# A change to a kernel

A Trainium2 kernel in raw Bass for eight cores. Each change is traced through the code before it is run; then its result is given, and at the end why.

## The reference

~~~python
import math
import jax, jax.numpy as jnp
from jax import lax
import numpy as np
D_MODEL = 1024
BATCH = 16
SEQ = 2048
DEPTH = 1
DEC_BATCH = 8
DEC_SEQ = 2048
PAST_LEN = 128
N_HEADS = 8
HEAD_DIM = 64
V_HEAD_DIM = 2 * HEAD_DIM
QK_WIDTH = 2 * N_HEADS * HEAD_DIM
V_WIDTH = N_HEADS * V_HEAD_DIM
N_FOURIER_GROUPS = 4
FOURIER_GROUP = 128
FOURIER_WIDTH = N_FOURIER_GROUPS * FOURIER_GROUP
IN_WIDTH = 2 * QK_WIDTH + V_WIDTH + FOURIER_WIDTH
N_BRANCHES = 2
D_FF = 4 * D_MODEL
ROPE_THETA = 10000.0
Q_BLOCK = 128
EPS = 1e-6
LAMBDA_STD = 0.1
kernel_name = "gated_diffattn_fnet_encoder"
def rmsnorm(x, g):
    xf = x.astype(jnp.float32)
    y = xf * lax.rsqrt(jnp.mean(xf * xf, axis=-1, keepdims=True) + EPS)
    return (y * g.astype(jnp.float32)).astype(x.dtype)
def rope(x):
    S, Dh = x.shape[2], x.shape[3]
    half = Dh // 2
    freqs = ROPE_THETA ** (-jnp.arange(half, dtype=jnp.float32) * 2.0 / Dh)
    ang = jnp.arange(S, dtype=jnp.float32)[:, None] * freqs[None, :]
    cos, sin = jnp.cos(ang), jnp.sin(ang)
    xf = x.astype(jnp.float32)
    x1, x2 = xf[..., :half], xf[..., half:]
    out = jnp.concatenate([x1 * cos - x2 * sin, x2 * cos + x1 * sin], axis=-1)
    return out.astype(x.dtype)
def diff_attention(q, k, v, lam):
    B, H2, S, Dh = q.shape
    nb = S // Q_BLOCK
    qb = q.reshape(B, H2, nb, Q_BLOCK, Dh).transpose(2, 0, 1, 3, 4)
    scale = Dh ** -0.5
    def block(qblk):
        s = jnp.einsum('bhqd,bhkd->bhqk', qblk, k, preferred_element_type=jnp.float32) * scale
        p = jax.nn.softmax(s, axis=-1).reshape(B, N_HEADS, 2, Q_BLOCK, S)
        a = p[:, :, 0] - lam * p[:, :, 1]
        return jnp.einsum('bhqk,bhkd->bhqd', a.astype(v.dtype), v)
    o = lax.map(block, qb)
    return o.transpose(1, 2, 0, 3, 4).reshape(B, N_HEADS, S, V_HEAD_DIM)
def encoder_layer(x, lambda_init, g_mix, w_in, g_q, g_k, lam_q1, lam_k1, lam_q2, lam_k2,
                  g_sub, w_attn_br, w_four_br, w_gate, b_gate, w_out, g_mlp, w_up, w_down):
    B, S, _ = x.shape
    h = rmsnorm(x, g_mix)
    proj = h @ w_in
    q, k, v, f = jnp.split(proj, [QK_WIDTH, 2 * QK_WIDTH, 2 * QK_WIDTH + V_WIDTH], axis=-1)
    q = rmsnorm(q.reshape(B, S, 2 * N_HEADS, HEAD_DIM), g_q).transpose(0, 2, 1, 3)
    k = rmsnorm(k.reshape(B, S, 2 * N_HEADS, HEAD_DIM), g_k).transpose(0, 2, 1, 3)
    q, k = rope(q), rope(k)
    v = v.reshape(B, S, N_HEADS, V_HEAD_DIM).transpose(0, 2, 1, 3)
    lam = (jnp.exp(jnp.sum(lam_q1.astype(jnp.float32) * lam_k1.astype(jnp.float32)))
           - jnp.exp(jnp.sum(lam_q2.astype(jnp.float32) * lam_k2.astype(jnp.float32)))
           + lambda_init)
    o = diff_attention(q, k, v, lam)
    o = rmsnorm(o, g_sub) * (1.0 - lambda_init)
    o = o.transpose(0, 2, 1, 3).reshape(B, S, V_WIDTH)
    attn_out = o @ w_attn_br
    fg = f.reshape(B, S, N_FOURIER_GROUPS, FOURIER_GROUP).astype(jnp.float32)
    fr = jnp.real(jnp.fft.fft2(fg, axes=(1, 3), norm='ortho')).astype(x.dtype)
    four_out = fr.reshape(B, S, FOURIER_WIDTH) @ w_four_br
    gates = jax.nn.sigmoid((h @ w_gate + b_gate).astype(jnp.float32)).astype(x.dtype)
    gates = gates.reshape(B, S, N_BRANCHES, D_MODEL)
    mixed = gates[:, :, 0] * attn_out + gates[:, :, 1] * four_out
    x = x + mixed @ w_out
    h2 = rmsnorm(x, g_mlp)
    u = jnp.square(jax.nn.relu(h2 @ w_up))
    return x + u @ w_down
def setup_inputs(seed: int = 0) -> dict:
    key = jax.random.key(seed)
    ks = jax.random.split(key, 20)
    f32 = jnp.float32
    def nrm(k, shape, scale):
        return jax.random.normal(k, shape, f32) * scale
    def gain(k, shape):
        return 1.0 + 0.02 * jax.random.normal(k, shape, f32)
    L = DEPTH
    return {
        "x_prompt": jax.random.normal(ks[0], (BATCH, SEQ, D_MODEL), f32),
        "x_sample": jax.random.normal(ks[1], (DEC_BATCH, DEC_SEQ, D_MODEL), f32),
        "g_mix": gain(ks[2], (L, D_MODEL)),
        "w_in": nrm(ks[3], (L, D_MODEL, IN_WIDTH), D_MODEL ** -0.5),
        "g_q": gain(ks[4], (L, HEAD_DIM)),
        "g_k": gain(ks[5], (L, HEAD_DIM)),
        "lam_q1": nrm(ks[6], (L, HEAD_DIM), LAMBDA_STD),
        "lam_k1": nrm(ks[7], (L, HEAD_DIM), LAMBDA_STD),
        "lam_q2": nrm(ks[8], (L, HEAD_DIM), LAMBDA_STD),
        "lam_k2": nrm(ks[9], (L, HEAD_DIM), LAMBDA_STD),
        "g_sub": gain(ks[10], (L, V_HEAD_DIM)),
        "w_attn_br": nrm(ks[11], (L, V_WIDTH, D_MODEL), V_WIDTH ** -0.5),
        "w_four_br": nrm(ks[12], (L, FOURIER_WIDTH, D_MODEL), FOURIER_WIDTH ** -0.5),
        "w_gate": nrm(ks[13], (L, D_MODEL, N_BRANCHES * D_MODEL), D_MODEL ** -0.5),
        "b_gate": nrm(ks[14], (L, N_BRANCHES * D_MODEL), 0.02),
        "w_out": nrm(ks[15], (L, D_MODEL, D_MODEL), D_MODEL ** -0.5),
        "g_mlp": gain(ks[16], (L, D_MODEL)),
        "w_up": nrm(ks[17], (L, D_MODEL, D_FF), D_MODEL ** -0.5),
        "w_down": nrm(ks[18], (L, D_FF, D_MODEL), D_FF ** -0.5),
    }
def reference(x_prompt, x_sample, g_mix, w_in, g_q, g_k, lam_q1, lam_k1, lam_q2, lam_k2,
              g_sub, w_attn_br, w_four_br, w_gate, b_gate, w_out, g_mlp, w_up, w_down):
    yp, ys = x_prompt, x_sample
    for l in range(DEPTH):
        lambda_init = 0.8 - 0.6 * math.exp(-0.3 * l)
        params = (g_mix[l], w_in[l], g_q[l], g_k[l], lam_q1[l], lam_k1[l], lam_q2[l], lam_k2[l],
                  g_sub[l], w_attn_br[l], w_four_br[l], w_gate[l], b_gate[l], w_out[l],
                  g_mlp[l], w_up[l], w_down[l])
        yp = encoder_layer(yp, lambda_init, *params)
        ys = encoder_layer(ys, lambda_init, *params)
    return (yp, ys)
~~~

## The kernel

This version passes the check below. Parts that the changes do not touch are left out, as marked.

~~~python
import math
from contextlib import ExitStack
import numpy as np
import ml_dtypes
import concourse.bass as bass
import concourse.mybir as mybir
from concourse.bass_utils import run_bass_kernel_spmd
F32 = mybir.dt.float32
BF16 = mybir.dt.bfloat16
AF = mybir.ActivationFunctionType
ALU = mybir.AluOpType
AX = mybir.AxisListType
N_CORES = 8
SEQ = 2048
DM = 1024
NSEQ_CORE = 3
NT = SEQ // 128
NTC = SEQ // 512
EPS = 1e-6
LAMBDA_INIT = 0.8 - 0.6 * math.exp(-0.3 * 0)
ENGS = ("pe", "act", "dve", "pool", "sp")
EMBED_WAIT = True
SEM_LAT = 0.12
DMA_LAT = 1.8
DMA_BW = 0.36e6
TABLE_US = 1.3
# ... lines 27 to 54 left out
class Instr:
    __slots__ = ("eng", "fn", "deps", "is_dma", "sem", "target", "signal", "dur", "stream", "idx", "nbytes", "table", "succ", "npred", "ready", "end", "tag", "t0", "t1", "acc", "st", "why", "desc")
    def __init__(self, eng, fn, is_dma=False):
        self.eng = eng
        self.fn = fn
# ... lines 60 to 64 left out
        self.dur = 0.1
        self.stream = 0
        self.idx = 0
        self.nbytes = 0
        self.table = 0
# ... lines 70 to 78 left out
class Prog:
    def __init__(self, nc, stack):
        self.nc = nc
        self.stack = stack
# ... lines 83 to 89 left out
        for e in ("pe", "act", "dve", "pool"):
            self.eng_sem[e] = stack.enter_context(nc.semaphore("ms_" + e))
        self.dma_sems = {}
        self.slot_last = {}
    def _track(self, ins, reads, writes):
        deps = ins.deps
        for r in reads:
# ... lines 97 to 117 left out
        self.all.append(ins)
    def op(self, eng, fn, reads=(), writes=(), dur=0.1, table=0):
        ins = Instr(eng, fn)
        ins.dur = dur
        ins.table = table
        self._track(ins, reads, writes)
        return ins
    def dma(self, eng, fn, slot, reads=(), writes=(), nbytes=0, dur=0.5, after=()):
        ins = Instr(eng, fn, is_dma=True)
        ins.dur = dur
        ins.nbytes = nbytes
        if slot not in self.dma_sems:
            sem = self.stack.enter_context(self.nc.semaphore("dq%d" % len(self.dma_sems)))
            self.dma_sems[slot] = [sem, 0]
        ent = self.dma_sems[slot]
        ent[1] += 16
        ins.sem, ins.target = ent[0], ent[1]
        last = self.slot_last.get(slot)
        if last is not None:
            ins.deps.append((last, 1))
        self.slot_last[slot] = ins
        for a in after:
            ins.deps.append((a, 0))
        self._track(ins, reads, writes)
        return ins
    @staticmethod
    def _needed(ins, dep, kind):
        if dep.is_dma:
            return True
        if dep.eng == ins.eng and not ins.is_dma:
            return ins.eng != "pe"
        return True
# ... lines 150 to 160 left out
        table = [0]
        dma_free = [0.0]
        def prio(ins):
            if ins.eng == "pe":
                return (0 if ins.stream == 1 else 1, ins.idx)
            if ins.eng == "sp":
                return (0 if ins.nbytes < 0 else 1, ins.idx if ins.stream == 0 else ins.idx)
            return (0 if ins.stream == 0 else 1, ins.idx)
# ... lines 169 to 268 left out
CELL = 256
WN = 66560
NSLOT = 6
def wvc(lo, n):
    return [("w", c) for c in range(lo // CELL, (lo + n + CELL - 1) // CELL)]
def build_program(nseq, debug=False):
    nc = bass.Bass("TRN2", target_bir_lowering=False)
    def din(name, shape, dt):
        return nc.dram_tensor(name, list(shape), dt, kind="ExternalInput").ap()
    def dscr(name, shape, dt):
        return nc.dram_tensor(name, list(shape), dt, kind="Internal").ap()
# ... lines 280 to 287 left out
    vecs_d = din("vecs", [128, 20], F32)
    gbc_d = din("gbc", [2, 128, 1024], F32)
    gqk_d = din("gqk", [128, 4, 64], F32)
    lams_d = din("lams", [128, 4, 64], F32)
    cmat_d = din("cmat", [128, 3, 128], BF16)
    rope_d = din("rope", [128, 2, 16, 64], F32)
    dft_d = din("dft", [2, 2, 128, 8, 512], BF16)
    zodd_d = din("zodd", [128, 520], BF16)
    y_d = nc.dram_tensor("y", [nseq * SEQ, DM], F32, kind="ExternalOutput").ap()
# ... lines 297 to 300 left out
    wb_up = dscr("wb_up", [8, 128, 4096], BF16)
    wb_down = dscr("wb_down", [8, 128, 4096], BF16)
    rt_d = dscr("rt", [16, 128, 256], F32)
    h_d = dscr("h", [nseq, 128, 8, SEQ], BF16)
    q_d = dscr("q", [nseq, 8, 128, SEQ], BF16)
    k_d = dscr("k", [nseq, 8, 128, SEQ], BF16)
# ... lines 307 to 309 left out
    with ExitStack() as st:
        P = Prog(nc, st)
        def sb(name, shape, dt):
            return st.enter_context(nc.sbuf_tensor("sb_" + name, list(shape), dt))
        pall = st.enter_context(nc.psum_tensor("pall", [128, 8, 512], F32))
        cmat = sb("cmat", [128, 3, 128], BF16)
        zodd = sb("zodd", [128, 520], BF16)
        vecs = sb("vecs", [128, 20], F32)
        sm = sb("sm", [128, 96], F32)
# ... lines 319 to 322 left out
        p1 = [sb("p1%d" % i, [128, SEQ], BF16) for i in range(2)]
        aT = [sb("aT%d" % i, [128, 2, SEQ], BF16) for i in range(3)]
        osb = sb("osb", [128, 512], F32)
        osq = sb("osq", [128, 512], BF16)
        ors = sb("ors", [128, 512], F32)
        oout = [sb("oout%d" % i, [128, 512], BF16) for i in range(2)]
        wr = sb("wr", [128, WN], BF16)
        onesm, ccm, nscm = [cmat[:, i, :] for i in range(3)]
        bg, gsub = vecs[:, 0:16], vecs[:, 16:17]
        epsc = sm[:, 0:1]
        neglam = sm[:, 1:2]
        gsub8 = sm[:, 2:3]
        def wvb(lo, n):
            return wr[:, lo:lo + n]
        def wvf(lo, n):
            return wr[:, lo:lo + n].bitcast(F32)
        def bank(i):
            return pall[:, i, :]
        def bres(i):
            return ("bank", i)
        def MM(out, lhsT, rhs, start, stop, reads, writes, n=512):
            P.op("pe", lambda e: e.matmul(out, lhsT=lhsT, rhs=rhs, start=start, stop=stop), reads, writes, dur=max(0.08, (n / 2.4 + 4) / 960.0))
        def ACT(out, in_, func, reads, writes, n, bias=None, scale=None, accum_out=None):
            kw = {}
            if bias is not None:
                kw["bias"] = bias
            if scale is not None:
                kw["scale"] = scale
            if accum_out is not None:
                kw["accum_out"] = accum_out
            tb = 2 if func == AF.Sigmoid else (1 if func in (AF.Exp, AF.Ln) else 0)
            r_ = P.op("act", lambda e: e.activation(out=out, in_=in_, func=func, **kw), reads, writes,
                      dur=(n + 205) / 1200.0 + (0.1 if accum_out is not None else 0.0), table=tb)
            r_.acc = accum_out is not None
            return r_
        def TT(out, in0, in1, op, reads, writes, n, fast=1, eng="dve"):
            return P.op(eng, lambda e: e.tensor_tensor(out=out, in0=in0, in1=in1, op=op), reads, writes, dur=(n / fast + 150) / 960.0)
        def STT(out, in0, scalar, in1, op0, op1, reads, writes, n):
            return P.op("dve", lambda e: e.scalar_tensor_tensor(out=out, in0=in0, scalar=scalar, in1=in1, op0=op0, op1=op1), reads, writes,
                        dur=(n + 200) / 960.0)
        def CP(out, in_, reads, writes, n, eng="dve"):
            if eng == "act":
                return ACT(out, in_, AF.Copy, reads, writes, n)
            return P.op(eng, lambda e: e.tensor_copy(out=out, in_=in_), reads, writes, dur=(n + 150) / 960.0)
        def DMA(q, out, in_, slot, reads, writes, nbytes, after=()):
            return P.dma(q, lambda e: e.dma_start(out=out, in_=in_), slot, reads=reads, writes=writes, nbytes=nbytes,
                         dur=0.55 if q == "sp" else 1.1, after=after)
        def DTR(out, in_, slot, reads, writes, tiles):
            return P.dma("sp", lambda e: e.dma_start_transpose(out=out, in_=in_), slot, reads=reads, writes=writes,
                         nbytes=-tiles * 5100, dur=0.1 + tiles * 0.019)
        DMA("sp", cmat[:], cmat_d, "c0", [], [("cmat",)], 98304)
        DMA("sp", vecs[:], vecs_d, "c1", [], [("vecs",)], 10240)
        DMA("sp", zodd[:], zodd_d, "c4", [], [("zodd",)], 133120)
        P.op("dve", lambda e: e.memset(epsc, EPS), [], [("sm", "eps")])
        for i in range(2):
            P.op("dve", lambda e, i=i: e.memset(qz[i][0][64:128, :], 0.0), [], [("qz", i, 0)], dur=1.2)
            P.op("dve", lambda e, i=i: e.memset(qz[i][1][0:64, :], 0.0), [], [("qz", i, 1)], dur=1.2)
        SL = 4096
        A_HT = 5 * SL
        HTN = 2064
        A_GB = A_HT + -(-8 * HTN // CELL) * CELL
        A_XA = (A_GB + 2048, A_GB + 4096)
        A_HB = (A_GB + 6144, A_GB + 7168)
        A_RT = (A_GB + 8192, A_GB + 8704)
        A_SQ = A_GB + 9216
        A_ZN = (A_SQ + 1024, A_SQ + 2048)
        A_T1 = A_SQ + 3072
        A_T2 = A_SQ + 4096
        A_QK = (A_SQ + 5120, A_SQ + 5632)
        A_ST = A_SQ + 6144
        A_VS = (A_ST + 8192, A_ST + 10240)
        assert A_VS[1] + 2048 <= WN
        F_E = A_GB
        F_O = F_E + 4096
        F_BS = (F_O + 4096, F_O + 5120)
        F_YC = F_O + 6144
        F_YS = F_YC + 2048
        F_WS = (F_YS + 2048, F_YS + 3072)
        F_FR = F_YS + 4096
        assert F_FR + 8192 <= WN
        D_O = NSLOT * SL
        D_H = D_O + 4096
        D_F = D_H + 4096
        D_MIX = D_F + 2048
        D_UT = D_MIX + 4096
        D_X1 = D_UT + 16384
        D_RL = (D_X1 + 8192, D_X1 + 8704)
        D_H2 = D_O
        D_GB = D_UT + 16384 - 2048
        D_HB = (D_UT + 16384 - 4096, D_UT + 16384 - 3072)
        assert D_RL[1] + 512 <= WN
        lt0 = A_ST
        lam_sb = wvf(lt0, 512).rearrange("p (a b) -> p a b", a=4)
        DMA("sp", lam_sb, lams_d, "c2", [], wvc(lt0, 512), 131072)
        gqk_sb = wvf(lt0 + 512, 512).rearrange("p (a b) -> p a b", a=4)
        DMA("sp", gqk_sb, gqk_d, "c3", [], wvc(lt0 + 512, 512), 131072)
        rp0 = lt0 + 1024
        DMA("sp", wvf(rp0, 4096).rearrange("p (a t n) -> p a t n", a=2, t=16), rope_d, "c5", [], wvc(rp0, 4096), 1048576)
        lt = wvf(A_SQ, 256)
        TT(lt[:, 0:64], lam_sb[:, 0, :], lam_sb[:, 1, :], ALU.mult, wvc(lt0, 512), wvc(A_SQ, 256), 64)
        TT(lt[:, 64:128], lam_sb[:, 2, :], lam_sb[:, 3, :], ALU.mult, wvc(lt0, 512), wvc(A_SQ, 256), 64)
        P.op("dve", lambda e: e.reduce_sum(out=sm[:, 4:5], in_=lt[:, 0:64], axis=AX.X), wvc(A_SQ, 256), [("sm", "l0")])
        P.op("dve", lambda e: e.reduce_sum(out=sm[:, 5:6], in_=lt[:, 64:128], axis=AX.X), wvc(A_SQ, 256), [("sm", "l1")])
        ACT(sm[:, 6:8], sm[:, 4:6], AF.Exp, [("sm", "l0"), ("sm", "l1")], [("sm", "e")], 2)
        TT(sm[:, 8:9], sm[:, 7:8], sm[:, 6:7], ALU.subtract, [("sm", "e")], [("sm", "d")], 1)
        P.op("dve", lambda e: e.tensor_scalar_add(out=neglam, in0=sm[:, 8:9], scalar1=-LAMBDA_INIT), [("sm", "d")], [("neglam",)])
        P.op("dve", lambda e: e.tensor_scalar_mul(out=gsub8, in0=gsub, scalar1=1.0 - LAMBDA_INIT), [("vecs",)], [("gsub8",)])
        rt0 = A_HT
        rts = wvf(rt0, 8192).rearrange("p (t k n) -> p t k n", t=16, k=4)
        rps = wvf(rp0, 4096).rearrange("p (a t n) -> p a t n", a=2, t=16)
        for kk, (which, a) in enumerate(((0, 0), (0, 1), (1, 0), (1, 1))):
            gv = gqk_sb[:, which * 2 + a, :].unsqueeze(1).to_broadcast([128, 16, 64])
            TT(rts[:, :, kk, :], rps[:, a], gv, ALU.mult, wvc(rp0, 4096) + wvc(lt0 + 512, 512), wvc(rt0, 8192), 1024)
        DMA("sp", rt_d.rearrange("t p n -> p t n"), wvf(rt0, 8192).rearrange("p (t n) -> p t n", t=16), "rtw", wvc(rt0, 8192), [("rt",)], 2097152)
        w_in_r = w_in_d.rearrange("(k p) n -> p k n", p=128)
        w_gate_r = w_gate_d.rearrange("(k p) n -> p k n", p=128)
        w_attn_r = w_attn_d.rearrange("(k p) n -> p k n", p=128)
# ... lines 440 to 456 left out
        ncv = [0]
        def convert(n, after):
            for _ in range(n):
                if conv:
                    dst, k, src, res = conv.pop(0)
                    DMA("pool", dst.rearrange("p (k n) -> p k n", k=k), src, ("cv", ncv[0] % 4), [], [res], 1 << 21, after=after)
                    ncv[0] += 1
        slot_n = [0]
        def wload(src, k, reads, q="sp", nslot=NSLOT, after=()):
            b = slot_n[0] % nslot
            slot_n[0] += 1
            dst = wvb(b * SL, SL)
            DMA(q, dst.rearrange("p (k n) -> p k n", k=k), src, ("ws", b, q), reads, wvc(b * SL, SL), 1 << (20 if q == "sp" else 21), after=after)
            return b
        wbn = [0]
        def wbank():
            b = wbn[0] % 3
            wbn[0] += 1
            return b
        def rstd_small(dst, src, reads, tag, scale, n):
            ACT(dst, src, AF.Ln, reads + [("sm", "eps")], [("sml", tag)], n, bias=epsc, scale=scale)
            ACT(dst, dst, AF.Exp, [("sml", tag)], [("smr", tag)], n, scale=-0.5)
        def stage_a(s):
# ... lines 480 to 487 left out
            def norm_tile(t):
                i = t % 2
                xa = wvf(A_XA[i], 2048)
                hb = wvb(A_HB[i], 1024)
                c_xa, c_hb = wvc(A_XA[i], 2048), wvc(A_HB[i], 1024)
                DMA("sp", xa, x_d[r0 + t * 128:r0 + (t + 1) * 128, :], ("xa", i), [], c_xa, 524288)
                ACT(hb, xa, AF.Square, c_xa, c_hb + [("ssx", i)], 1024, accum_out=sm[:, 10 + i:11 + i])
                rstd_small(sm[:, 12 + i:13 + i], sm[:, 10 + i:11 + i], [("ssx", i)], ("x", i), 1.0 / DM, 1)
                STT(hb, xa, sm[:, 12 + i:13 + i], wvf(A_GB, 2048), ALU.mult, ALU.mult, c_xa + [("smr", ("x", i))] + wvc(A_GB, 2048), c_hb, 1024)
                DTR(hT[:, :, t * 128:(t + 1) * 128], hb, ("hd", i), c_hb, [("hTt", t)], 64)
            for t in range(NT):
                norm_tile(t)
# ... lines 500 to 502 left out
            def proj(bk, bw, cols):
                for k in range(8):
                    MM(bank(bk), cols(k), wvb(bw * SL + k * 512, 512), k == 0, k == 7, hread + wvc(bw * SL + k * 512, 512), [bres(bk)])
            for ps in range(2):
                bw = {}
                for nm, c0 in (("k", 1024 + ps * 512), ("q", ps * 512), ("v", 2048 + ps * 512)):
                    bw[nm] = wload(w_in_r[:, :, c0:c0 + 512], 8, [], q="pool", nslot=5)
                for t in range(NT):
# ... lines 511 to 516 left out
                    for wi, nm in enumerate(("k", "q")):
# ... lines 518 to 521 left out
                        P.op("dve", lambda e, so=so: e.reduce_sum(out=sm[:, so:so + 8], in_=wvf(A_SQ, 1024).rearrange("p (m d) -> p m d", m=8), axis=AX.X),
                             wvc(A_SQ, 1024), [("ssq", wi)], dur=0.69)
                        rstd_small(sm[:, so + 16:so + 24], sm[:, so:so + 8], [("ssq", wi)], ("q", wi), 1.0 / 64, 8)
                        zn = wvf(A_ZN[wi], 1024)
                        czn = wvc(A_ZN[wi], 1024)
                        rb = sm[:, so + 16:so + 24].unsqueeze(2).to_broadcast([128, 8, 64])
                        TT(zn.rearrange("p (m d) -> p m d", m=8), bank(bk).rearrange("p (m d) -> p m d", m=8), rb, ALU.mult,
                           [bres(bk), ("smr", ("q", wi))], czn, 512)
                        kk = 2 if nm == "k" else 0
                        cg = rt[:, kk, :].unsqueeze(1).to_broadcast([128, 8, 64])
                        TT(wvf(A_T1, 1024).rearrange("p (m d) -> p m d", m=8), zn.rearrange("p (m d) -> p m d", m=8), cg, ALU.mult,
                           czn + wvc(A_RT[ri], 512), wvc(A_T1, 1024), 512)
                        zv = zn.rearrange("p (m d) -> p m d", m=8)
                        t2v = wvf(A_T2, 1024).rearrange("p (m d) -> p m d", m=8)
                        for hf in range(2):
                            sg = rt[:, kk + 1, hf * 32:(hf + 1) * 32].unsqueeze(1).to_broadcast([128, 8, 32])
                            TT(t2v[:, :, hf * 32:(hf + 1) * 32], zv[:, :, (1 - hf) * 32:(2 - hf) * 32], sg, ALU.mult,
                               czn + wvc(A_RT[ri], 512), wvc(A_T2, 1024), 256)
                        TT(wvb(A_QK[wi], 512), wvf(A_T1, 1024), wvf(A_T2, 1024), ALU.add, wvc(A_T1, 1024) + wvc(A_T2, 1024), wvc(A_QK[wi], 512), 512)
                        so_ = A_ST + (wi * 2 + tg % 2) * 2048
                        stg = wvb(so_, 2048).rearrange("p (h t) -> p h t", h=4)
                        DTR(stg[:, :, tl * 128:(tl + 1) * 128], wvb(A_QK[wi], 512), ("qkt", wi), wvc(A_QK[wi], 512), wvc(so_, 2048), 32)
# ... lines 544 to 549 left out
                    vo = A_VS[tg % 2]
                    vs = wvb(vo, 2048).rearrange("p (h t d) -> p h t d", h=4, t=4)
                    CP(vs[:, :, tl, :], bank(bk).rearrange("p (h d) -> p h d", h=4), [bres(bk)], wvc(vo, 2048), 512, eng="act")
                    if tl == 3:
                        vd = v_d[s].rearrange("h p (t d) -> p h t d", d=128)
                        DMA("sp", vd[:, ps * 4:(ps + 1) * 4, tg * 4:(tg + 1) * 4, :], vs, ("vst", tg % 2), wvc(vo, 2048), [("v_d", s, ps, tg)], 524288)
            bF = wload(w_in_r[:, :, 3072:3584], 8, [], q="pool", nslot=5)
            hAll = [("hTt", t) for t in range(NT)]
            CP(hT[:, :, 2048:2049], hT[:, :, 1024:1025], hAll, [("hx", s)], 8)
            hR = wvb(F_FR, 8192).rearrange("p (k t) -> p k t", k=8)
# ... lines 560 to 611 left out
        gn = [0]
        hn = [0]
        def stage_c(s, half):
            P.cur = 1
            P.tag = "C%d%d" % (s, half)
            for h in range(8):
                hb_ = hn[0] % 2
                hn[0] += 1
                ps = h // 4
                DMA("sp", kb[hb_][:], k_d[s, h], ("kb", hb_), [("k_d", s, ps, tg) for tg in range(4)], [("kb", hb_)], 524288)
                for m in range(2):
                    DMA("sp", qz[hb_][m][64 * m:64 * (m + 1), :], q_d[s, h, 64 * m:64 * (m + 1), half * 1024:(half + 1) * 1024], ("qz", hb_, m),
                        [("q_d", s, ps, half * 2 + i) for i in range(2)], [("qz", hb_, m)], 131072)
                DMA("sp", vb[hb_][:], v_d[s, h], ("vb", hb_), [("v_d", s, ps, tg) for tg in range(4)], [("vb", hb_)], 524288)
                for qt in range(8):
                    r = qn[0] % 3
                    r1 = qn[0] % 2
                    pr = (qn[0] // 2) % 3
                    qn[0] += 1
                    sc = 48 + 8 * r
                    P0, P1 = p0[r], p1[r1]
                    for m in range(2):
                        for j in range(2):
                            sl = 3 + 2 * (un[0] % 2)
                            un[0] += 1
                            for c in range(2):
                                MM(bank(sl + c), qz[hb_][m][:, qt * 128:(qt + 1) * 128], kb[hb_][:, (2 * j + c) * 512:(2 * j + c + 1) * 512], True, True,
                                   [("qz", hb_, m), ("kb", hb_)], [bres(sl + c)])
                            dst = (P0, P1)[m]
                            x_ = ACT(dst[:, j * 1024:(j + 1) * 1024].rearrange("p (a b) -> p a b", a=2), pall[:, sl:sl + 2, :], AF.Exp,
                                     [bres(sl), bres(sl + 1)], [("p", m, (r, r1)[m], j), ("ss", r, m, j)], 1024, scale=0.125,
                                     accum_out=sm[:, sc + 2 * m + j:sc + 2 * m + j + 1])
                    if s == 0 and half == 0 and qt == 0:
                        convert(4, [x_])
                    ssv = sm[:, sc:sc + 4].rearrange("p (m j) -> p m j", j=2)
                    TT(sm[:, sc + 4:sc + 6].unsqueeze(2), ssv[:, :, 0:1], ssv[:, :, 1:2], ALU.add, [("ss", r, m, j) for m in range(2) for j in range(2)],
                       [("s2", r)], 2)
                    P.op("dve", lambda e, sc=sc: e.reciprocal(out=sm[:, sc + 6:sc + 8], in_=sm[:, sc + 4:sc + 6]), [("s2", r)], [("r2", r)], dur=0.18)
                    rp1 = [("p", 1, r1, 0), ("p", 1, r1, 1)]
                    rp0 = [("p", 0, r, 0), ("p", 0, r, 1)]
                    P.op("dve", lambda e, P1=P1, sc=sc: e.tensor_scalar(out=P1[:], in0=P1[:], scalar1=sm[:, sc + 7:sc + 8], scalar2=neglam,
                                                                       op0=ALU.mult, op1=ALU.mult), rp1 + [("r2", r), ("neglam",)], rp1, dur=0.75)
                    STT(P0[:], P0[:], sm[:, sc + 6:sc + 7], P1[:], ALU.mult, ALU.add, rp0 + rp1 + [("r2", r)], rp0, 2048)
                    at = aT[pr][:, qt % 2, :].rearrange("p (k q) -> p k q", k=16)
                    DTR(at, P0[:], ("aT", pr, qt % 2), rp0, [("aT", pr, qt % 2)], 128)
                    if qt % 2 == 1:
                        qq = (qt // 2) % 2
                        av = aT[pr][:].rearrange("p b (k q) -> p b k q", k=16)
                        for kt in range(16):
                            MM(pall[:, 7, qq * 256:(qq + 1) * 256].rearrange("p (b q) -> p b q", b=2), vb[hb_][:, kt * 128:(kt + 1) * 128], av[:, :, kt, :],
                               kt == 0, kt == 15, [("vb", hb_), ("aT", pr, 0), ("aT", pr, 1)], [bres(7)], n=256)
                    if qt % 4 == 3:
                        qc = half * 2 + qt // 4
                        oi = gn[0] % 2
                        gn[0] += 1
                        CP(osb[:], bank(7), [bres(7)], [("osb",)], 512)
                        ACT(osq[:], osb[:], AF.Square, [("osb",)], [("osq",)], 512)
                        MM(bank(7), onesm, osq[:], True, True, [("osq",), ("cmat",)], [bres(7)])
                        ACT(ors[:], bank(7), AF.Ln, [bres(7), ("sm", "eps")], [("ors",)], 512, bias=epsc, scale=1.0)
                        ACT(ors[:], ors[:], AF.Exp, [("ors",)], [("ors",)], 512, scale=-0.5)
                        STT(oout[oi][:], osb[:], gsub8, ors[:], ALU.mult, ALU.mult, [("osb",), ("ors",), ("gsub8",)], [("oout", oi)], 512)
                        DMA("sp", o_d[s, h][:, qc * 512:(qc + 1) * 512], oout[oi][:], ("ost", oi), [("oout", oi)], [("o_d", s, h, qc)], 131072)
        def stage_d(s, c):
            P.cur = 0
            P.tag = "D%d%d" % (s, c)
# ... lines 677 to 686 left out
            def G(gi, j):
                return D_UT + (gi * 8 + j) * 1024
# ... lines 689 to 754 left out
            for ch in range(2):
                bwd = [wload(wb_down[ch * 4 + fq].rearrange("p (k n) -> p k n", k=8), 8, [("wb", "down", ch * 4 + fq)]) for fq in range(4)]
                for tt in range(4):
# ... lines 758 to 763 left out
                    TT(wvf(xo, 1024), bank(bk), wvf(xo, 1024), ALU.add, [bres(bk)] + wvc(xo, 1024), wvc(xo, 1024), 512)
            DMA("sp", y_d[r0:r0 + 512, :].rearrange("(t p) d -> p t d", p=128), x1v, "yst", wvc(D_X1, 8192), [("y", s, c)], 1 << 21)
        stage_a(0)
        for s in range(nseq):
            for half in range(2):
                stage_c(s, half)
                if half == 0 and s + 1 < nseq:
                    stage_a(s + 1)
                for c in (half * 2, half * 2 + 1):
                    stage_d(s, c)
        yres = [("y", s, tc) for s in range(nseq) for tc in range(NTC)]
        P.cur = 0
        P.op("sp", lambda e: None, yres, [], dur=0.0)
# ... lines 777 to 779 left out
def _consts():
    bf = ml_dtypes.bfloat16
    onesm = np.full((128, 128), 1.0 / 128, np.float32)
    c = np.arange(128)
    ang = 2.0 * np.pi * ((c[:, None] * c[None, :]) % 128) / 128.0
    cc = np.cos(ang) / np.sqrt(128.0)
    nsc = -np.sin(ang) / np.sqrt(128.0)
    cmat = np.stack([onesm, cc, nsc], axis=1).astype(bf)
    half = 32
    freqs = (np.float32(10000.0) ** (-np.arange(half, dtype=np.float32) * np.float32(2.0) / np.float32(64))).astype(np.float32)
    angs = (np.arange(SEQ, dtype=np.float32)[:, None] * freqs[None, :]).astype(np.float32)
# ... lines 791 to 799 left out
    zodd = np.zeros((128, 520), np.float32)
# ... lines 801 to 804 left out
_CACHE = {}
def _run(xs, weights, nseq, debug=False):
    if "consts" not in _CACHE:
        _CACHE["consts"] = _consts()
    cmat, rope, dft, zodd = _CACHE["consts"]
# ... lines 810 to 814 left out
    vecs = np.zeros((128, 20), np.float32)
# ... lines 816 to 847 left out
~~~

## The check

Each version is built for the chip and then run in the instruction-level simulator with its race detector on. The run must end, and the outputs must be finite and agree with the reference within bounds. A version can fail by a data race, a semaphore race, a deadlock, NaN or inf, wrong values, a read of memory that it has not written, or a refusal by the build. The simulator fills memory that was never written with NaN and refuses most reads of bytes that still belong to an earlier tile.

## Change 1, to the kernel above

~~~diff
--- before.py
+++ after.py
@@ -266,8 +266,10 @@
                         elif ins.signal:
                             r.then_inc(ins.sem, 1)
                 getattr(block, handles[e])(body)
+ORDER = "A0 C00 A1 D00 D01 C01 D02 D03 C10 A2 D10 D11 C11 D12 D13 C20 D20 D21 C21 D22 D23"
+CONV = (1, 1, 2, 1)
 CELL = 256
-WN = 66560
+WN = 64768
 NSLOT = 6
 def wvc(lo, n):
     return [("w", c) for c in range(lo // CELL, (lo + n + CELL - 1) // CELL)]
@@ -289,7 +291,7 @@
     gbc_d = din("gbc", [2, 128, 1024], F32)
     gqk_d = din("gqk", [128, 4, 64], F32)
     lams_d = din("lams", [128, 4, 64], F32)
-    cmat_d = din("cmat", [128, 3, 128], BF16)
+    cmat_d = din("cmat", [128, 4, 128], BF16)
     rope_d = din("rope", [128, 2, 16, 64], F32)
     dft_d = din("dft", [2, 2, 128, 8, 512], BF16)
     zodd_d = din("zodd", [128, 520], BF16)
@@ -300,6 +302,7 @@
     wb_out = dscr("wb_out", [2, 128, 4096], BF16)
     wb_up = dscr("wb_up", [8, 128, 4096], BF16)
     wb_down = dscr("wb_down", [8, 128, 4096], BF16)
+    wb_in = dscr("wb_in", [7, 128, 4096], BF16)
     rt_d = dscr("rt", [16, 128, 256], F32)
     h_d = dscr("h", [nseq, 128, 8, SEQ], BF16)
     q_d = dscr("q", [nseq, 8, 128, SEQ], BF16)
@@ -312,7 +315,7 @@
         def sb(name, shape, dt):
             return st.enter_context(nc.sbuf_tensor("sb_" + name, list(shape), dt))
         pall = st.enter_context(nc.psum_tensor("pall", [128, 8, 512], F32))
-        cmat = sb("cmat", [128, 3, 128], BF16)
+        cmat = sb("cmat", [128, 4, 128], BF16)
         zodd = sb("zodd", [128, 520], BF16)
         vecs = sb("vecs", [128, 20], F32)
         sm = sb("sm", [128, 96], F32)
@@ -322,12 +325,13 @@
         p0 = [sb("p0%d" % i, [128, SEQ], BF16) for i in range(3)]
         p1 = [sb("p1%d" % i, [128, SEQ], BF16) for i in range(2)]
         aT = [sb("aT%d" % i, [128, 2, SEQ], BF16) for i in range(3)]
+        epsm = sb("epsm", [128, 128], BF16)
+        dg = [sb("dg%d" % i, [128, 4, 128], BF16) for i in range(2)]
         osb = sb("osb", [128, 512], F32)
-        osq = sb("osq", [128, 512], BF16)
         ors = sb("ors", [128, 512], F32)
         oout = [sb("oout%d" % i, [128, 512], BF16) for i in range(2)]
         wr = sb("wr", [128, WN], BF16)
-        onesm, ccm, nscm = [cmat[:, i, :] for i in range(3)]
+        onesm, ccm, nscm, ident = [cmat[:, i, :] for i in range(4)]
         bg, gsub = vecs[:, 0:16], vecs[:, 16:17]
         epsc = sm[:, 0:1]
         neglam = sm[:, 1:2]
@@ -352,11 +356,12 @@
                 kw["accum_out"] = accum_out
             tb = 2 if func == AF.Sigmoid else (1 if func in (AF.Exp, AF.Ln) else 0)
             r_ = P.op("act", lambda e: e.activation(out=out, in_=in_, func=func, **kw), reads, writes,
-                      dur=(n + 205) / 1200.0 + (0.1 if accum_out is not None else 0.0), table=tb)
+                      dur=(n + 205) / 1200.0 + (0.2 if accum_out is not None else 0.0), table=tb)
             r_.acc = accum_out is not None
             return r_
         def TT(out, in0, in1, op, reads, writes, n, fast=1, eng="dve"):
-            return P.op(eng, lambda e: e.tensor_tensor(out=out, in0=in0, in1=in1, op=op), reads, writes, dur=(n / fast + 150) / 960.0)
+            return P.op(eng, lambda e: e.tensor_tensor(out=out, in0=in0, in1=in1, op=op), reads, writes,
+                        dur=1.2 if eng == "pool" else (n / fast + 150) / 960.0)
         def STT(out, in0, scalar, in1, op0, op1, reads, writes, n):
             return P.op("dve", lambda e: e.scalar_tensor_tensor(out=out, in0=in0, scalar=scalar, in1=in1, op0=op0, op1=op1), reads, writes,
                         dur=(n + 200) / 960.0)
@@ -369,11 +374,9 @@
                          dur=0.55 if q == "sp" else 1.1, after=after)
         def DTR(out, in_, slot, reads, writes, tiles):
             return P.dma("sp", lambda e: e.dma_start_transpose(out=out, in_=in_), slot, reads=reads, writes=writes,
-                         nbytes=-tiles * 5100, dur=0.1 + tiles * 0.019)
-        DMA("sp", cmat[:], cmat_d, "c0", [], [("cmat",)], 98304)
-        DMA("sp", vecs[:], vecs_d, "c1", [], [("vecs",)], 10240)
-        DMA("sp", zodd[:], zodd_d, "c4", [], [("zodd",)], 133120)
+                         nbytes=-tiles * 9290, dur=0.6 + tiles * 0.012)
         P.op("dve", lambda e: e.memset(epsc, EPS), [], [("sm", "eps")])
+        P.op("dve", lambda e: e.memset(epsm[:], EPS), [], [("epsm",)])
         for i in range(2):
             P.op("dve", lambda e, i=i: e.memset(qz[i][0][64:128, :], 0.0), [], [("qz", i, 0)], dur=1.2)
             P.op("dve", lambda e, i=i: e.memset(qz[i][1][0:64, :], 0.0), [], [("qz", i, 1)], dur=1.2)
@@ -385,9 +388,8 @@
         A_HB = (A_GB + 6144, A_GB + 7168)
         A_RT = (A_GB + 8192, A_GB + 8704)
         A_SQ = A_GB + 9216
-        A_ZN = (A_SQ + 1024, A_SQ + 2048)
-        A_T1 = A_SQ + 3072
-        A_T2 = A_SQ + 4096
+        A_T1 = (A_SQ + 1024, A_SQ + 2048)
+        A_T2 = (A_SQ + 3072, A_SQ + 4096)
         A_QK = (A_SQ + 5120, A_SQ + 5632)
         A_ST = A_SQ + 6144
         A_VS = (A_ST + 8192, A_ST + 10240)
@@ -411,29 +413,33 @@
         D_GB = D_UT + 16384 - 2048
         D_HB = (D_UT + 16384 - 4096, D_UT + 16384 - 3072)
         assert D_RL[1] + 512 <= WN
-        lt0 = A_ST
-        lam_sb = wvf(lt0, 512).rearrange("p (a b) -> p a b", a=4)
-        DMA("sp", lam_sb, lams_d, "c2", [], wvc(lt0, 512), 131072)
-        gqk_sb = wvf(lt0 + 512, 512).rearrange("p (a b) -> p a b", a=4)
-        DMA("sp", gqk_sb, gqk_d, "c3", [], wvc(lt0 + 512, 512), 131072)
-        rp0 = lt0 + 1024
-        DMA("sp", wvf(rp0, 4096).rearrange("p (a t n) -> p a t n", a=2, t=16), rope_d, "c5", [], wvc(rp0, 4096), 1048576)
-        lt = wvf(A_SQ, 256)
-        TT(lt[:, 0:64], lam_sb[:, 0, :], lam_sb[:, 1, :], ALU.mult, wvc(lt0, 512), wvc(A_SQ, 256), 64)
-        TT(lt[:, 64:128], lam_sb[:, 2, :], lam_sb[:, 3, :], ALU.mult, wvc(lt0, 512), wvc(A_SQ, 256), 64)
-        P.op("dve", lambda e: e.reduce_sum(out=sm[:, 4:5], in_=lt[:, 0:64], axis=AX.X), wvc(A_SQ, 256), [("sm", "l0")])
-        P.op("dve", lambda e: e.reduce_sum(out=sm[:, 5:6], in_=lt[:, 64:128], axis=AX.X), wvc(A_SQ, 256), [("sm", "l1")])
-        ACT(sm[:, 6:8], sm[:, 4:6], AF.Exp, [("sm", "l0"), ("sm", "l1")], [("sm", "e")], 2)
-        TT(sm[:, 8:9], sm[:, 7:8], sm[:, 6:7], ALU.subtract, [("sm", "e")], [("sm", "d")], 1)
-        P.op("dve", lambda e: e.tensor_scalar_add(out=neglam, in0=sm[:, 8:9], scalar1=-LAMBDA_INIT), [("sm", "d")], [("neglam",)])
-        P.op("dve", lambda e: e.tensor_scalar_mul(out=gsub8, in0=gsub, scalar1=1.0 - LAMBDA_INIT), [("vecs",)], [("gsub8",)])
-        rt0 = A_HT
-        rts = wvf(rt0, 8192).rearrange("p (t k n) -> p t k n", t=16, k=4)
-        rps = wvf(rp0, 4096).rearrange("p (a t n) -> p a t n", a=2, t=16)
-        for kk, (which, a) in enumerate(((0, 0), (0, 1), (1, 0), (1, 1))):
-            gv = gqk_sb[:, which * 2 + a, :].unsqueeze(1).to_broadcast([128, 16, 64])
-            TT(rts[:, :, kk, :], rps[:, a], gv, ALU.mult, wvc(rp0, 4096) + wvc(lt0 + 512, 512), wvc(rt0, 8192), 1024)
-        DMA("sp", rt_d.rearrange("t p n -> p t n"), wvf(rt0, 8192).rearrange("p (t n) -> p t n", t=16), "rtw", wvc(rt0, 8192), [("rt",)], 2097152)
+        def setup():
+            DMA("sp", cmat[:], cmat_d, "c0", [], [("cmat",)], 98304)
+            DMA("sp", vecs[:], vecs_d, "c1", [], [("vecs",)], 10240)
+            DMA("sp", zodd[:], zodd_d, "c4", [], [("zodd",)], 133120)
+            lt0 = A_ST
+            lam_sb = wvf(lt0, 512).rearrange("p (a b) -> p a b", a=4)
+            DMA("sp", lam_sb, lams_d, "c2", [], wvc(lt0, 512), 131072)
+            gqk_sb = wvf(lt0 + 512, 512).rearrange("p (a b) -> p a b", a=4)
+            DMA("sp", gqk_sb, gqk_d, "c3", [], wvc(lt0 + 512, 512), 131072)
+            rp0 = lt0 + 1024
+            DMA("sp", wvf(rp0, 4096).rearrange("p (a t n) -> p a t n", a=2, t=16), rope_d, "c5", [], wvc(rp0, 4096), 1048576)
+            lt = wvf(A_SQ, 256)
+            TT(lt[:, 0:64], lam_sb[:, 0, :], lam_sb[:, 1, :], ALU.mult, wvc(lt0, 512), wvc(A_SQ, 256), 64)
+            TT(lt[:, 64:128], lam_sb[:, 2, :], lam_sb[:, 3, :], ALU.mult, wvc(lt0, 512), wvc(A_SQ, 256), 64)
+            P.op("dve", lambda e: e.reduce_sum(out=sm[:, 4:5], in_=lt[:, 0:64], axis=AX.X), wvc(A_SQ, 256), [("sm", "l0")])
+            P.op("dve", lambda e: e.reduce_sum(out=sm[:, 5:6], in_=lt[:, 64:128], axis=AX.X), wvc(A_SQ, 256), [("sm", "l1")])
+            ACT(sm[:, 6:8], sm[:, 4:6], AF.Exp, [("sm", "l0"), ("sm", "l1")], [("sm", "e")], 2)
+            TT(sm[:, 8:9], sm[:, 7:8], sm[:, 6:7], ALU.subtract, [("sm", "e")], [("sm", "d")], 1)
+            P.op("dve", lambda e: e.tensor_scalar_add(out=neglam, in0=sm[:, 8:9], scalar1=-LAMBDA_INIT), [("sm", "d")], [("neglam",)])
+            P.op("dve", lambda e: e.tensor_scalar_mul(out=gsub8, in0=gsub, scalar1=1.0 - LAMBDA_INIT), [("vecs",)], [("gsub8",)])
+            rt0 = 3 * SL
+            rts = wvf(rt0, 8192).rearrange("p (t k n) -> p t k n", t=16, k=4)
+            rps = wvf(rp0, 4096).rearrange("p (a t n) -> p a t n", a=2, t=16)
+            for kk, (which, a) in enumerate(((0, 0), (0, 1), (1, 0), (1, 1))):
+                gv = gqk_sb[:, which * 2 + a, :].unsqueeze(1).to_broadcast([128, 16, 64])
+                TT(rts[:, :, kk, :], rps[:, a], gv, ALU.mult, wvc(rp0, 4096) + wvc(lt0 + 512, 512), wvc(rt0, 8192), 1024)
+            DMA("sp", rt_d.rearrange("t p n -> p t n"), wvf(rt0, 8192).rearrange("p (t n) -> p t n", t=16), "rtw", wvc(rt0, 8192), [("rt",)], 2097152)
         w_in_r = w_in_d.rearrange("(k p) n -> p k n", p=128)
         w_gate_r = w_gate_d.rearrange("(k p) n -> p k n", p=128)
         w_attn_r = w_attn_d.rearrange("(k p) n -> p k n", p=128)
@@ -474,8 +480,8 @@
             wbn[0] += 1
             return b
         def rstd_small(dst, src, reads, tag, scale, n):
-            ACT(dst, src, AF.Ln, reads + [("sm", "eps")], [("sml", tag)], n, bias=epsc, scale=scale)
-            ACT(dst, dst, AF.Exp, [("sml", tag)], [("smr", tag)], n, scale=-0.5)
+            ACT(dst, src, AF.Ln, reads + [("sm", "eps")], [("smr", tag)], n, bias=epsc, scale=scale)
+            ACT(dst, dst, AF.Exp, [("smr", tag)], [("smr", tag)], n, scale=-0.5)
         def stage_a(s):
             P.cur = 0
             P.tag = "A%d" % s
@@ -494,19 +500,29 @@
                 ACT(hb, xa, AF.Square, c_xa, c_hb + [("ssx", i)], 1024, accum_out=sm[:, 10 + i:11 + i])
                 rstd_small(sm[:, 12 + i:13 + i], sm[:, 10 + i:11 + i], [("ssx", i)], ("x", i), 1.0 / DM, 1)
                 STT(hb, xa, sm[:, 12 + i:13 + i], wvf(A_GB, 2048), ALU.mult, ALU.mult, c_xa + [("smr", ("x", i))] + wvc(A_GB, 2048), c_hb, 1024)
-                DTR(hT[:, :, t * 128:(t + 1) * 128], hb, ("hd", i), c_hb, [("hTt", t)], 64)
+                return DTR(hT[:, :, t * 128:(t + 1) * 128], hb, ("hd", i), c_hb, [("hTt", t)], 64)
+            marks = []
             for t in range(NT):
-                norm_tile(t)
+                marks.append(norm_tile(t))
+                if s == 0 and t == 1:
+                    setup()
             for c in range(NTC):
                 DMA("sp", h_d[s][:, :, c * 512:(c + 1) * 512], hT[:, :, c * 512:(c + 1) * 512], ("hst", c), [("hTt", 4 * c + i) for i in range(4)],
                     [("h_d", s, c)], 1 << 20)
+            def wload_in(j, after=()):
+                if s > 0:
+                    return wload(wb_in[j].rearrange("p (k n) -> p k n", k=8), 8, [("wbin", j)], nslot=5)
+                b = wload(w_in_r[:, :, j * 512:(j + 1) * 512], 8, [], q="pool", nslot=5, after=after)
+                DMA("sp", wb_in[j], wvb(b * SL, SL), ("wis", j % 2), wvc(b * SL, SL), [("wbin", j)], 1 << 20)
+                return b
             def proj(bk, bw, cols):
                 for k in range(8):
                     MM(bank(bk), cols(k), wvb(bw * SL + k * 512, 512), k == 0, k == 7, hread + wvc(bw * SL + k * 512, 512), [bres(bk)])
+            nq = {"k": 0, "q": 0, "v": 2}
             for ps in range(2):
                 bw = {}
                 for nm, c0 in (("k", 1024 + ps * 512), ("q", ps * 512), ("v", 2048 + ps * 512)):
-                    bw[nm] = wload(w_in_r[:, :, c0:c0 + 512], 8, [], q="pool", nslot=5)
+                    bw[nm] = wload_in(c0 // 512, (marks[4 + nq[nm]],) if ps else ((marks[nq[nm]],) if nm != "k" else ()))
                 for t in range(NT):
                     tg, tl = t // 4, t % 4
                     hread = [("hTt", t)]
@@ -521,23 +537,20 @@
                         so = 16 + 8 * wi
                         P.op("dve", lambda e, so=so: e.reduce_sum(out=sm[:, so:so + 8], in_=wvf(A_SQ, 1024).rearrange("p (m d) -> p m d", m=8), axis=AX.X),
                              wvc(A_SQ, 1024), [("ssq", wi)], dur=0.69)
+                        kk = 2 if nm == "k" else 0
+                        t1, t2 = wvf(A_T1[wi], 1024), wvf(A_T2[wi], 1024)
+                        ct1, ct2 = wvc(A_T1[wi], 1024), wvc(A_T2[wi], 1024)
+                        zn = bank(bk)
+                        cg = rt[:, kk, :].unsqueeze(1).to_broadcast([128, 8, 64])
+                        TT(t1.rearrange("p (m d) -> p m d", m=8), zn.rearrange("p (m d) -> p m d", m=8), cg, ALU.mult, [bres(bk)] + wvc(A_RT[ri], 512), ct1, 512)
+                        z4 = zn.rearrange("p (m h d) -> p m h d", m=8, h=2)[:, :, ::-1, :]
+                        sg = rt[:, kk + 1, :].rearrange("p (h d) -> p h d", h=2).unsqueeze(1).to_broadcast([128, 8, 2, 32])
+                        TT(t2.rearrange("p (m h d) -> p m h d", m=8, h=2), z4, sg, ALU.mult, [bres(bk)] + wvc(A_RT[ri], 512), ct2, 512)
+                        TT(t1, t1, t2, ALU.add, ct1 + ct2, ct1, 512, eng="pool")
                         rstd_small(sm[:, so + 16:so + 24], sm[:, so:so + 8], [("ssq", wi)], ("q", wi), 1.0 / 64, 8)
-                        zn = wvf(A_ZN[wi], 1024)
-                        czn = wvc(A_ZN[wi], 1024)
                         rb = sm[:, so + 16:so + 24].unsqueeze(2).to_broadcast([128, 8, 64])
-                        TT(zn.rearrange("p (m d) -> p m d", m=8), bank(bk).rearrange("p (m d) -> p m d", m=8), rb, ALU.mult,
-                           [bres(bk), ("smr", ("q", wi))], czn, 512)
-                        kk = 2 if nm == "k" else 0
-                        cg = rt[:, kk, :].unsqueeze(1).to_broadcast([128, 8, 64])
-                        TT(wvf(A_T1, 1024).rearrange("p (m d) -> p m d", m=8), zn.rearrange("p (m d) -> p m d", m=8), cg, ALU.mult,
-                           czn + wvc(A_RT[ri], 512), wvc(A_T1, 1024), 512)
-                        zv = zn.rearrange("p (m d) -> p m d", m=8)
-                        t2v = wvf(A_T2, 1024).rearrange("p (m d) -> p m d", m=8)
-                        for hf in range(2):
-                            sg = rt[:, kk + 1, hf * 32:(hf + 1) * 32].unsqueeze(1).to_broadcast([128, 8, 32])
-                            TT(t2v[:, :, hf * 32:(hf + 1) * 32], zv[:, :, (1 - hf) * 32:(2 - hf) * 32], sg, ALU.mult,
-                               czn + wvc(A_RT[ri], 512), wvc(A_T2, 1024), 256)
-                        TT(wvb(A_QK[wi], 512), wvf(A_T1, 1024), wvf(A_T2, 1024), ALU.add, wvc(A_T1, 1024) + wvc(A_T2, 1024), wvc(A_QK[wi], 512), 512)
+                        TT(wvb(A_QK[wi], 512).rearrange("p (m d) -> p m d", m=8), t1.rearrange("p (m d) -> p m d", m=8), rb, ALU.mult,
+                           ct1 + [("smr", ("q", wi))], wvc(A_QK[wi], 512), 512)
                         so_ = A_ST + (wi * 2 + tg % 2) * 2048
                         stg = wvb(so_, 2048).rearrange("p (h t) -> p h t", h=4)
                         DTR(stg[:, :, tl * 128:(tl + 1) * 128], wvb(A_QK[wi], 512), ("qkt", wi), wvc(A_QK[wi], 512), wvc(so_, 2048), 32)
@@ -553,7 +566,7 @@
                     if tl == 3:
                         vd = v_d[s].rearrange("h p (t d) -> p h t d", d=128)
                         DMA("sp", vd[:, ps * 4:(ps + 1) * 4, tg * 4:(tg + 1) * 4, :], vs, ("vst", tg % 2), wvc(vo, 2048), [("v_d", s, ps, tg)], 524288)
-            bF = wload(w_in_r[:, :, 3072:3584], 8, [], q="pool", nslot=5)
+            bF = wload_in(6)
             hAll = [("hTt", t) for t in range(NT)]
             CP(hT[:, :, 2048:2049], hT[:, :, 1024:1025], hAll, [("hx", s)], 8)
             hR = wvb(F_FR, 8192).rearrange("p (k t) -> p k t", k=8)
@@ -641,17 +654,22 @@
                             x_ = ACT(dst[:, j * 1024:(j + 1) * 1024].rearrange("p (a b) -> p a b", a=2), pall[:, sl:sl + 2, :], AF.Exp,
                                      [bres(sl), bres(sl + 1)], [("p", m, (r, r1)[m], j), ("ss", r, m, j)], 1024, scale=0.125,
                                      accum_out=sm[:, sc + 2 * m + j:sc + 2 * m + j + 1])
-                    if s == 0 and half == 0 and qt == 0:
-                        convert(4, [x_])
+                    if s == 0 and qt % 4 == 0:
+                        convert(CONV[half * 2 + qt // 4], [x_])
                     ssv = sm[:, sc:sc + 4].rearrange("p (m j) -> p m j", j=2)
                     TT(sm[:, sc + 4:sc + 6].unsqueeze(2), ssv[:, :, 0:1], ssv[:, :, 1:2], ALU.add, [("ss", r, m, j) for m in range(2) for j in range(2)],
                        [("s2", r)], 2)
-                    P.op("dve", lambda e, sc=sc: e.reciprocal(out=sm[:, sc + 6:sc + 8], in_=sm[:, sc + 4:sc + 6]), [("s2", r)], [("r2", r)], dur=0.18)
+                    P.op("dve", lambda e, sc=sc: e.reciprocal(out=sm[:, sc + 6:sc + 7], in_=sm[:, sc + 5:sc + 6]), [("s2", r)], [("r2", r)], dur=0.18)
+                    P.op("dve", lambda e, sc=sc: e.tensor_scalar(out=sm[:, sc + 7:sc + 8], in0=sm[:, sc + 6:sc + 7], scalar1=sm[:, sc + 4:sc + 5], scalar2=neglam,
+                                                                op0=ALU.mult, op1=ALU.mult), [("s2", r), ("r2", r), ("neglam",)], [("c2", r)], dur=0.18)
                     rp1 = [("p", 1, r1, 0), ("p", 1, r1, 1)]
                     rp0 = [("p", 0, r, 0), ("p", 0, r, 1)]
-                    P.op("dve", lambda e, P1=P1, sc=sc: e.tensor_scalar(out=P1[:], in0=P1[:], scalar1=sm[:, sc + 7:sc + 8], scalar2=neglam,
-                                                                       op0=ALU.mult, op1=ALU.mult), rp1 + [("r2", r), ("neglam",)], rp1, dur=0.75)
-                    STT(P0[:], P0[:], sm[:, sc + 6:sc + 7], P1[:], ALU.mult, ALU.add, rp0 + rp1 + [("r2", r)], rp0, 2048)
+                    P.op("dve", lambda e, P1=P1, sc=sc: e.tensor_scalar_mul(out=P1[:], in0=P1[:], scalar1=sm[:, sc + 7:sc + 8]),
+                         rp1 + [("c2", r)], rp1, dur=0.8)
+                    TT(P0[:], P0[:], P1[:], ALU.add, rp0 + rp1, rp0, 2048, fast=2)
+                    g2 = gn[0] % 2
+                    P.op("dve", lambda e, sc=sc, g2=g2, qi=qt % 4: e.tensor_scalar(out=dg[g2][:, qi, :], in0=ident, scalar1=sm[:, sc + 4:sc + 5], scalar2=sm[:, sc + 4:sc + 5],
+                                                                                 op0=ALU.mult, op1=ALU.mult), [("s2", r), ("cmat",)], [("dg", g2, qt % 4)], dur=0.2)
                     at = aT[pr][:, qt % 2, :].rearrange("p (k q) -> p k q", k=16)
                     DTR(at, P0[:], ("aT", pr, qt % 2), rp0, [("aT", pr, qt % 2)], 128)
                     if qt % 2 == 1:
@@ -665,9 +683,11 @@
                         oi = gn[0] % 2
                         gn[0] += 1
                         CP(osb[:], bank(7), [bres(7)], [("osb",)], 512)
-                        ACT(osq[:], osb[:], AF.Square, [("osb",)], [("osq",)], 512)
-                        MM(bank(7), onesm, osq[:], True, True, [("osq",), ("cmat",)], [bres(7)])
-                        ACT(ors[:], bank(7), AF.Ln, [bres(7), ("sm", "eps")], [("ors",)], 512, bias=epsc, scale=1.0)
+                        ACT(oout[oi][:], osb[:], AF.Square, [("osb",)], [("oout", oi)], 512)
+                        MM(bank(7), onesm, oout[oi][:], True, False, [("oout", oi), ("cmat",)], [bres(7)])
+                        for qi in range(4):
+                            MM(pall[:, 7, qi * 128:(qi + 1) * 128], epsm[:], dg[oi][:, qi, :], False, qi == 3, [("dg", oi, qi), ("epsm",)], [bres(7)], n=128)
+                        ACT(ors[:], bank(7), AF.Ln, [bres(7)], [("ors",)], 512)
                         ACT(ors[:], ors[:], AF.Exp, [("ors",)], [("ors",)], 512, scale=-0.5)
                         STT(oout[oi][:], osb[:], gsub8, ors[:], ALU.mult, ALU.mult, [("osb",), ("ors",), ("gsub8",)], [("oout", oi)], 512)
                         DMA("sp", o_d[s, h][:, qc * 512:(qc + 1) * 512], oout[oi][:], ("ost", oi), [("oout", oi)], [("o_d", s, h, qc)], 131072)
@@ -763,14 +783,9 @@
                     xo = D_X1 + tt * 2048 + ch * 1024
                     TT(wvf(xo, 1024), bank(bk), wvf(xo, 1024), ALU.add, [bres(bk)] + wvc(xo, 1024), wvc(xo, 1024), 512)
             DMA("sp", y_d[r0:r0 + 512, :].rearrange("(t p) d -> p t d", p=128), x1v, "yst", wvc(D_X1, 8192), [("y", s, c)], 1 << 21)
-        stage_a(0)
-        for s in range(nseq):
-            for half in range(2):
-                stage_c(s, half)
-                if half == 0 and s + 1 < nseq:
-                    stage_a(s + 1)
-                for c in (half * 2, half * 2 + 1):
-                    stage_d(s, c)
+        for tok in ORDER.split():
+            f = {"A": stage_a, "C": stage_c, "D": stage_d}[tok[0]]
+            f(*[int(x) for x in tok[1:]])
         yres = [("y", s, tc) for s in range(nseq) for tc in range(NTC)]
         P.cur = 0
         P.op("sp", lambda e: None, yres, [], dur=0.0)
@@ -784,7 +799,7 @@
     ang = 2.0 * np.pi * ((c[:, None] * c[None, :]) % 128) / 128.0
     cc = np.cos(ang) / np.sqrt(128.0)
     nsc = -np.sin(ang) / np.sqrt(128.0)
-    cmat = np.stack([onesm, cc, nsc], axis=1).astype(bf)
+    cmat = np.stack([onesm, cc, nsc, np.eye(128, dtype=np.float32)], axis=1).astype(bf)
     half = 32
     freqs = (np.float32(10000.0) ** (-np.arange(half, dtype=np.float32) * np.float32(2.0) / np.float32(64))).astype(np.float32)
     angs = (np.arange(SEQ, dtype=np.float32)[:, None] * freqs[None, :]).astype(np.float32)
~~~

### Trace

1. Hunks, in order.
 - `ORDER` and `CONV = (1, 1, 2, 1)` are added, and `WN` goes 66560 → 64768.
 - `cmat` gains a fourth matrix, `ident`. DRAM `wb_in` [7,128,4096] is added.
 - `epsm` and `dg` are added and `osq` is removed.
 - Cost numbers change. The Pool `TT` gets a new duration.
 - `A_ZN` goes, and `A_T1`/`A_T2` become pairs.
 - The initial loads move into `setup()`, with `rt0 = 3 * SL`.
 - `rstd_small` uses one resource name. `norm_tile` returns its transpose.
 - `wload_in` caches converted `w_in` tiles.
 - Rope is applied before the norm, straight from PSUM, with a reversed view and a Pool add.
 - Convert calls are spread by `CONV`.
 - The softmax is left unnormalised by s0. Epsilon enters through bank 7 by four extra matmuls.
 - The stage loop becomes `ORDER`.

2. Space inside `wr`. A_HT = 20480, and 8·2064 = 16512 rounds to 16640, so A_GB = 37120, A_SQ = 46336, A_ST = 52480 and A_VS = (60672, 62720). The end is 64768, which equals `WN`. D_UT = 38912, D_X1 = 55296 and D_RL[1] = 64000, so the end is 64512. F_FR = 53504 and ends at 61696. All asserts hold. Per-partition change: +256 (cmat) +256 (epsm) +2048 (dg) −1024 (osq) −3584 (wr) = −2048 bytes. Space closes.

3. Does `setup()` collide with `norm_tile`? Its scratch is at A_ST 52480..57600, at A_SQ, and at 12288..20480 (weight slots 3 and 4). The normalised tiles use A_GB up to 45312, and hT ends at 36992. The slot 3 and 4 `wload`s name `wvc(b * SL, SL)`, the same cells that the rt store reads. `("rt",)` is written in trace order before the projection loop. Closed.

4. Rope. Old: t2 half hf = z half (1−hf) × sine half hf. New: `[:, :, ::-1, :]` pairs the same halves. The reversed view is [128,8,2,32], three free dims, with one PSUM input and one SBUF input. The row factor `rb` is constant over d within a head and multiplies the sum afterwards, so the algebra is equal. The Pool add touches `t1` and `t2` only, both SBUF, which the Trainium skill's PSUM page requires of GpSimd. Its cells are named in reads and writes, and `_needed` asks for a wait on every non-PE dependency. Closed.

5. `wload_in`. The j values are k 2 and 3, q 0 and 1, v 4 and 5, and F 6, so all seven tiles are written in A0. A1 and A2 read `("wbin", j)` after those writes in trace order. `marks[0]`, `[2]`, `[4]` and `[6]` exist because all 16 tiles are appended first. The store reads the slot cells, so a refill of slot 0 or 1 must follow it. Closed.

6. Softmax algebra. `sc+6` = 1/s1 and `sc+7` = s0·neglam/s1. P0 + c·P1 is s0 times the old value, so o' = s0·o. The rms then needs mean(o'²) + eps·s0². `dg` = ident·s0², and `epsm` contracted with it gives eps·s0²[q]. Column order: qt%4 = 2·qq + b, matching bank 7 columns qq·256 + b·128. `g2 = gn[0] % 2` equals `oi`, since `gn` rises only at qt%4 == 3. Closed.

7. Bank 7 flags. The `onesm` matmul has start True over 512 columns and sets the written bits. The four 128-column matmuls have start False and add. By the Trainium skill's PSUM page a matmul without `first_mm` accumulates where the bit is set. `oout[oi]` as square scratch is named in reads and writes, including against the earlier output DMA. `Ln` without `bias` has a positive argument. Closed.

8. Convert calls. Old: `if s == 0 and half == 0 and qt == 0: convert(4, [x_])`, 8 heads × 4 = up to 32 pops, all in C00. New: `if s == 0 and qt % 4 == 0: convert(CONV[half * 2 + qt // 4], [x_])`. In C00, qt = 0 pops 1 and qt = 4 pops 1, giving 2 per head. Head 0 leaves 2 popped, head 3 leaves 8, head 7 leaves 16. In C01 each head pops 2 + 1 = 3, up to 24 more.

9. Is 16 enough before the first reader? `ORDER` has C00, A1, D00, D01, and then C01. Each pop writes one tile through `dst.rearrange("p (k n) -> p k n", k=k)`, so `dst` is one [128,4096] slab. The printed scratch tensors `wb_out` (2), `wb_up` (8) and `wb_down` (8) already need 18 slabs. The attention, gate and Fourier weights come on top. The list itself is left out, as is most of `stage_d`. The printed call sites give 16, which is below 18.

10. Who reads an unconverted slab? `stage_d` prints `wload(wb_down[ch * 4 + fq]...` for ch 0..1 and fq 0..3, with reads `("wb", "down", ch * 4 + fq)`. D00 therefore reads all eight down slabs. With at most 16 pops, at least two slabs of out, up or down are still unwritten when D00 is traced. The convert DMA that would write them is traced in C01, after the read. A dependency on a later-traced writer cannot be formed by a read, and the later write can only be ordered after the read. So this is neither a race nor a cycle: the load takes never-written DRAM.

11. What follows? Those bytes are filled with NaN. The weight load copies them into a slot, the matmul carries them into PSUM, and for a down slab `TT(wvf(xo, 1024), bank(bk), ...)` puts them into `x1v` and `y_d`. The data is NaN rather than a finite wrong value. A convert call inside the omitted part of `stage_d` or `stage_a` would save it, but the printed lines show none, and the old pops, up to 32, needed none.

12. Remaining places. `rstd_small` with one name orders both writes of `dst`. `ORDER` visits all 12 D stages for three sequences, each C after its A. No fault there.

13. Weighing. The layout, rope, epsilon and Pool work all close. The convert count does not: 16 slabs are ready before D00, against at least 18 needed. The forecast is NaN carried from unwritten `wb_*` scratch into the first outputs. A direct report of the unwritten read is the nearest alternative, and an unseen convert call is the main way to a pass.

Verdict before the run: it produces NaN or inf (chance of passing: 36 in 100).

### Result

The version produced NaN or inf.

~~~text
NonfiniteError: wb_up has 524288 nan elements, 100%
~~~

## Trying a fix

Steps 8 to 10 found this fault. 524288 = 128·4096 is one fully unwritten slab of `wb_up`; `CONV` gives 16 pops before D00, too few. All conversions must be traced in C00: (2, 2, 0, 0) restores its earlier pops, up to 32, while keeping them spread.

~~~diff
--- before.py
+++ after.py
@@ -268,5 +268,5 @@
                 getattr(block, handles[e])(body)
 ORDER = "A0 C00 A1 D00 D01 C01 D02 D03 C10 A2 D10 D11 C11 D12 D13 C20 D20 D21 C21 D22 D23"
-CONV = (1, 1, 2, 1)
+CONV = (2, 2, 0, 0)
 CELL = 256
 WN = 64768
~~~

C00 now pops up to 2 slabs at qt 0 and up to 2 at qt 4 in each of 8 heads, up to 32 in all, the count that sufficed before. Every later `wload` of a slab then finds its writer in trace order. No space or new resource is added. The remaining risks are a fault in stage D or the later sequences that the NaN hid, or a numerical error from the epsilon path. Both look small. Chance of passing: 88 in 100.

The patched version passed the check.

The run confirms that popping up to 32 slabs in C00 is enough; the patched version was not run on a chip. The patch cures the fault and gives up the change's spreading into C01, where every call now pops none. "All conversions must be traced in C00" is too strong: each must be traced before its first reader, likely in D00, and A1, which `ORDER` puts between C00 and D00, could issue some. The run tested no other hunk alone.

## Why change 1 failed

The rule comes from the code: each pop of `conv` issues the DMA that fills one `wb_*` slab, and that DMA must be traced before the slab's reader. Before the change all pops came in C00, ahead of every D stage. Which slab the message means, and that the read is in D00, is likely; the queue order is not printed. On a chip (not run), the load would take whatever the scratch DRAM held as MLP weights, so the results would be wrong too.

The trace in hindsight. The forecast was right. Steps 8 to 10 decided it. The space sum recounts to −2048 bytes and the C01 pops to at most 24. Steps 9 to 11 rested in part on left-out lines: the `conv` list, the `stage_d` reads of `wb_out` and `wb_up`, and the absence of a further convert call. The failing run settles that no hidden convert call saves the version. Step 11 followed the NaN to `y_d` through a down slab; the message stops earlier, at a `wb_up` slab. No second fault was named, and the patched version showed none in the check.

To carry over. When deferred conversions are spread over stages and the stage order becomes a list, count the pops issued before the first stage that reads the slabs and compare them with the slabs it needs.
